# A change to a kernel

A Trainium2 kernel in Tile. Each change is traced through the code before it is run; then its result is given, and at the end why.

## The inputs

From the reference program:

~~~python
D_MODEL = 1024
BATCH = 1
SEQ = 1024
DEPTH = 1
DEC_BATCH = 1
DEC_SEQ = 1024
PAST_LEN = 128
F_WIDTH = D_MODEL
F_GROUPS = 4
F_GROUP_DIM = F_WIDTH // F_GROUPS
H_WIDTH = D_MODEL
H_ORDER = 2
N_DIR = 2
SHORT_CONV = 3
FILT_EMB = 33
FILT_BANDS = (FILT_EMB - 1) // 2
FILT_HIDDEN = 64
N_BRANCH = 2
RMS_EPS = 1e-6
DECAY_TARGET = 1e-2
FAST_DECAY_PCT = 0.3
SLOW_DECAY_PCT = 1.5
PROJ_COLS = 2 * F_WIDTH + (H_ORDER + 1) * H_WIDTH + H_WIDTH + N_BRANCH * D_MODEL
kernel_name = "fourier_hyena_gated_encoder"
_drawn_inputs = setup_inputs
def setup_inputs(seed: int = 0) -> dict:
    key = jax.random.key(seed)
    ks = jax.random.split(key, 20)
    f32 = jnp.float32
    nrm = lambda k, shape, s: jax.random.normal(k, shape, f32) * s
    base_decay = jnp.abs(jnp.linspace(math.log(DECAY_TARGET) / FAST_DECAY_PCT,
                                      math.log(DECAY_TARGET) / SLOW_DECAY_PCT,
                                      H_WIDTH, dtype=f32))
    decay = jnp.broadcast_to(base_decay, (DEPTH, N_DIR, H_ORDER, H_WIDTH))
    decay = decay + nrm(ks[11], (DEPTH, N_DIR, H_ORDER, H_WIDTH), 0.1)
    return {
        "x_prompt": nrm(ks[0], (BATCH, SEQ, D_MODEL), 1.0),
        "x_sample": nrm(ks[1], (DEC_BATCH, DEC_SEQ, D_MODEL), 1.0),
        "g_pre": 1.0 + nrm(ks[2], (DEPTH, D_MODEL), 0.02),
        "w_in": nrm(ks[3], (DEPTH, D_MODEL, PROJ_COLS), D_MODEL ** -0.5),
        "w_short": nrm(ks[4], (DEPTH, SHORT_CONV, 3 * H_WIDTH), SHORT_CONV ** -0.5),
        "filt_w1": nrm(ks[5], (DEPTH, FILT_EMB, FILT_HIDDEN), FILT_EMB ** -0.5),
        "filt_b1": nrm(ks[6], (DEPTH, FILT_HIDDEN), 0.1),
        "filt_freq1": 1.0 + nrm(ks[7], (DEPTH, FILT_HIDDEN), 0.05),
        "filt_w2": nrm(ks[8], (DEPTH, FILT_HIDDEN, FILT_HIDDEN), FILT_HIDDEN ** -0.5),
        "filt_b2": nrm(ks[9], (DEPTH, FILT_HIDDEN), 0.1),
        "filt_freq2": 1.0 + nrm(ks[10], (DEPTH, FILT_HIDDEN), 0.05),
        "filt_w3": nrm(ks[12], (DEPTH, FILT_HIDDEN, N_DIR * H_ORDER * H_WIDTH),
                       FILT_HIDDEN ** -0.5),
        "filt_decay": decay,
        "hyena_d": nrm(ks[13], (DEPTH, H_ORDER, H_WIDTH), 0.1),
        "w_fourier_out": nrm(ks[14], (DEPTH, F_WIDTH, D_MODEL), F_WIDTH ** -0.5),
        "w_hyena_out": nrm(ks[15], (DEPTH, H_WIDTH, D_MODEL), H_WIDTH ** -0.5),
        "b_merge": nrm(ks[16], (DEPTH, N_BRANCH * D_MODEL), 0.01),
        "w_out": nrm(ks[17], (DEPTH, D_MODEL, D_MODEL), D_MODEL ** -0.5),
        "g_post": 1.0 + nrm(ks[18], (DEPTH, D_MODEL), 0.02),
    }
def setup_inputs(seed=0):
    import zlib
    import numpy as np
    out = dict(_drawn_inputs(seed))
    spreads = {}
    factors = {'w_short': 4.295,
     'filt_w1': 6.69,
     'filt_b1': 8.0,
     'filt_freq1': 8.0,
     'filt_w2': 6.327,
     'filt_b2': 8.0,
     'filt_freq2': 8.0,
     'filt_w3': 6.168,
     'filt_decay': 8.0,
     'hyena_d': 3.872,
     'w_hyena_out': 4.272,
     'b_merge': 8.0,
     'g_post': 12.266,
     'w_fourier_out': 3.627}
    for name, (base, spread) in spreads.items():
        noise = np.random.default_rng([zlib.crc32(name.encode()), seed]).standard_normal(out[name].shape)
        drawn = base * np.exp(spread * noise) if base else spread * noise
        out[name] = __import__('jax').numpy.asarray(drawn.astype(out[name].dtype))
    for name, factor in factors.items():
        out[name] = (out[name] * factor).astype(out[name].dtype)
    return out
~~~

## The kernel

This version passes the check below. Parts that the changes do not touch are left out, as marked.

~~~python
import math
from contextlib import ExitStack, contextmanager
import numpy as np
import concourse.bass as bass
import concourse.tile as tile
from concourse import mybir
F32 = mybir.dt.float32
F32R = mybir.dt.float32r
I32 = mybir.dt.int32
AF = mybir.ActivationFunctionType
ALU = mybir.AluOpType
MUL, ADD, SUB = ALU.mult, ALU.add, ALU.subtract
P = 128
D = 1024
L = 1024
# ... lines 16 to 30 left out
def _tables():
# ... lines 32 to 35 left out
    for pi, (f1, hf) in enumerate(PAIRS):
# ... lines 37 to 50 left out
        ct, st = np.cos(ang), np.sin(ang)
# ... lines 52 to 97 left out
    for m in range(4):
        order.append(256 * m + 128 + np.arange(P))
        order.append(256 * m + 127 - np.arange(P))
# ... lines 101 to 118 left out
for _pi, (_f1, _hf) in enumerate(PAIRS):
# ... lines 120 to 124 left out
class Rooms:
    FIRST = ("q", "w3", "t1", "dec", "db", "x", "yl", "yh")
    def __init__(self, first, rest):
        self.first, self.rest = first, rest
    def tile(self, shape, dtype, tag, name, bufs):
        return (self.first if tag in self.FIRST else self.rest).tile(shape, dtype, tag=tag, name=name, bufs=bufs)
class K:
# ... lines 132 to 137 stand in the diff
            self.rounded = nc.scalar.copy(h, src)
        else:
            nc.vector.tensor_copy(h, src)
        self.left = self.sub(eng, l, src, h)
    def stt(self, eng, out, a, s, b, op0=MUL, op1=ADD):
# ... lines 143 to 152 left out
    def mm(self, out, lhsT, rhs, start, stop, shared=False):
        return self.nc.tensor.matmul(out, lhsT, rhs, start=start, stop=stop, skip_group_check=shared)
    def setup(self, ctx):
        tc, nc, a = self.tc, self.nc, self.a
        self.cp = cp = ctx.enter_context(tc.tile_pool(name="cp", bufs=1))
        self.ps = ctx.enter_context(tc.tile_pool(name="ps", bufs=2, space=bass.MemoryType.PSUM))
# ... lines 159 to 163 left out
        self.ident = ld("ident", [P, P], a["c_id"], nc.gpsimd)
# ... lines 165 to 170 left out
        self.ones = cp.tile([P, 2], F32, name="ones")
        nc.gpsimd.memset(self.ones, 1.0)
# ... lines 173 to 185 left out
        self.d_wo = [dt(f"d_wo{k}", [P, D]) for k in range(8)]
# ... lines 187 to 189 left out
    def psum(self, tag, bufs, name, n=512):
        return (self.pm if tag == "mm" else self.ps).tile([P, n], F32, tag=tag, name=name, bufs=bufs)
# ... lines 192 to 237 left out
    def hidden(self, layer, px, pf):
# ... lines 239 to 248 left out
        else:
            h = px.tile([P, 512], F32, tag="eo", name="hd_1", bufs=2)
# ... lines 251 to 256 left out
        p = self.psum("mm", 4, "phd")
        nc.tensor.matmul(p, w, z, start=True, stop=True)
        if layer == 0:
            warm = self.psum("X", 2, "warm")
            for _ in range(WARM):
                nc.tensor.matmul(warm[:, 0:P], self.ident, self.ident, start=True, stop=True)
# ... lines 263 to 267 left out
    def norm(self, b, px, pf):
# ... lines 269 to 272 left out
        for m in range(8):
            x = px.tile([P, D], F32, tag="x", name=f"x{b}_{m}", bufs=3)
            with tc.issue_after(self.stored.ins):
                nc.sync.dma_start(x, a[f"x{b}"][m * P:(m + 1) * P, :])
            sq = px.tile([P, D], F32, tag="xg", name="sq", bufs=2)
            nc.scalar.activation(sq, x, AF.Square, accum_out=ss[:, m:m + 1])
            if m % 4 == 3:
                q = slice(m - 3, m + 1)
                self.rstd(px, rs[:, q], ss[:, q], 4)
                for j in range(m - 3, m + 1):
                    nc.vector.tensor_scalar(dg[:, j], self.ident, rs[:, j:j + 1], None, op0=MUL)
    ROWS = ((0, 7, 1, 6), (2, 5, 3, 4))
    def load_rows(self, h, px, pf):
        for m, t in zip(self.ROWS[h], (("ee0", "ee1", "oo0", "oo1"), ("fA", "fB", None, None))[h]):
            if t:
                x = pf.tile([P, D], F32, tag=t, name=f"x0_{m}", bufs=1)
            else:
                x = px.tile([P, D], F32, tag="x", name=f"x0_{m}", bufs=3)
            self.nc.sync.dma_start(x, self.a["x0"][m * P:(m + 1) * P, :])
            self.xs[m] = x
    def first_half(self, pw, W, fo, px, pf, later, sine):
        nc, tc, a = self.nc, self.tc, self.a
        xs = self.xs = {}
        ss = px.tile([P, 8], F32, tag="ss", name="ss0")
        rs = self.rs = px.tile([P, 8], F32, tag="rs", name="rs0")
        low, root, sq4 = [px.tile([P, 8], F32, name=f"{n}0", bufs=1) for n in ("low", "root", "sqr")]
        fv, we, wo, tp, xg, eo = {}, {}, {}, {}, {}, {}
        pair = lambda t: t.rearrange("p (a b) -> p a b", a=2)
# ... lines 301 to 307 stand in the diff
            we[kp] = px.tile([P, 2, 260], F32, tag="dg", name="wes", bufs=1)
            wo[kp] = pf.tile([P, 2, 256], F32, tag=f"qp{1 - kp % 2}", name="wos", bufs=1)
            for j in range(2):
                w = fv[kp, j]
                self.add("dve", pair(we[kp][:, j]), w[:, :, 0], w[:, :, 1])
                self.sub("dve", pair(wo[kp][:, j]), w[:, :, 0, 0:P], w[:, :, 1, 0:P])
        def cast(kp):
            for i, r in enumerate((we[kp], wo[kp])):
                nc.scalar.copy(W[i][0][:, ks(kp)], r)
        def lows(kp):
            for i, r in enumerate((we[kp], wo[kp])):
                self.sub("dve", W[i][1][:, ks(kp)], r, W[i][0][:, ks(kp)])
        def square(h, j, eng):
            x, o = xs[self.ROWS[h][j]], ss[:, 4 * h + j:4 * h + j + 1]
            if eng == "act":
                nc.scalar.activation(scrap[0], x, AF.Square, accum_out=o)
            else:
                nc.vector.tensor_tensor_reduce(scrap[1], x, x, 1.0, 0.0, MUL, ADD, o)
        def norms(h):
            q = slice(4 * h, 4 * h + 4)
            nc.scalar.activation(root[:, q], ss[:, q], AF.Sqrt, bias=eps, scale=1.0 / D)
            nc.vector.tensor_scalar(low[:, q], ss[:, q], -0.5 / D, -0.5 * RMS_EPS, op0=MUL, op1=ADD)
            nc.vector.reciprocal(rs[:, q], root[:, q])
            self.mul("dve", sq4[:, q], rs[:, q], rs[:, q])
            self.mul("dve", sq4[:, q], sq4[:, q], low[:, q])
            self.stt("dve", rs[:, q], sq4[:, q], 1.5, rs[:, q], ADD, MUL)
        def scale(h, n):
            for j in range(4):
                x, s = xs[self.ROWS[h][j]][:, 512 * n:512 * n + 512], rs[:, 4 * h + j:4 * h + j + 1]
                if j < 2:
                    nc.vector.tensor_scalar(x, x, s, None, op0=MUL)
                else:
                    nc.scalar.mul(x, x, s)
        def trans(h, kp):
            for j in range(2):
                k = 2 * kp + j
                t = tp[h, kp, j] = self.psum("T", 2, "tpx")
                for q, m in enumerate(sorted(self.ROWS[h])):
                    nc.tensor.transpose(t[:, q * P:(q + 1) * P], xs[m][:, k * P:(k + 1) * P], self.ident)
        def evac(h, kp):
            t = xg[h, kp] = px.tile([P, 2, 514], F32, tag="xg", name=f"xg0_{h}{kp}", bufs=2)
            self.cleared = nc.gpsimd.memset(t[:, :, 512 + h:514], 0.0)
            if h:
                nc.scalar.copy(t[:, :, 512:513], fo["r6"][:, ks(kp)].unsqueeze(2))
            for j in range(2):
                k = 2 * kp + j
                nc.scalar.activation(t[:, j, 0:512], tp[h, kp, j], AF.Copy, scale=self.gpre[:, k:k + 1])
# ... lines 355 to 363 stand in the diff
        def fold(h, kp):
            t = xg[h, kp]
            e = eo[h, kp] = px.tile([P, 2, 2, 2, P], F32, tag="eo", name="eo", bufs=2)
            fw = t[:, :, 0:256].rearrange("p k (a r) -> p k r a", r=2)
            bw = t[:, :, 512:256:-1].rearrange("p k (a r) -> p k r a", r=2)
            self.add("dve", e[:, :, 0], fw, bw)
            self.sub("dve", e[:, :, 1], fw, bw)
        def part(n, h, kp):
            t = fo[("eh", "el")[n]][:, ks(kp), :, :, P * h:P * h + P]
            return t.rearrange("p k e r a -> p (k e r) a")
        def high(h, kp):
# ... lines 375 to 446 stand in the diff
        nc.sync.dma_start(xt.rearrange("p m c -> p (m c)"), a["x1c"][k])
        xg = px.tile([P, L + 2], F32, tag="xg", name=f"xg{b}_{k}", bufs=2)
        nc.gpsimd.memset(xg[:, L:L + 2], 0.0)
        for n in range(2):
            tp = self.psum("mm", 4, "tpx")
            for q in range(4):
                m = 4 * n + q
                self.mm(tp[:, q * P:(q + 1) * P], xt[:, m], self.diag[:, m], True, True)
            nc.scalar.activation(xg[:, 512 * n:512 * n + 512], tp, AF.Copy, scale=self.gpre[:, k:k + 1])
        nc.sync.dma_start(self.d_x[b][k], xg[:, 0:L])
        eo = px.tile([P, 2, 2, 256], F32, tag="eo", name="eo", bufs=2)
        fw = xg[:, 0:512].rearrange("p (a r) -> p r a", r=2)
        bw = xg[:, 1024:512:-1].rearrange("p (a r) -> p r a", r=2)
        self.add("dve", eo[:, 0], fw, bw)
        self.sub("pool", eo[:, 1], fw, bw)
        self.split(fo["eh"][:, k], fo["el"][:, k], eo, "dve", "act")
        x5 = fo["x5"][:, k]
        hi = x5[:, b:b + 33:32]
        nc.scalar.copy(hi, xg[:, 512:513].to_broadcast([P, 2]))
        nc.scalar.activation(x5[:, 2 + b:35 + b:32], hi.bitcast(F32), AF.Identity, bias=xg[:, 512:513], scale=-1.0)
    def open_weights(self, pw):
        return [[pw.tile([P, 8, n], F32R, tag=f"{t}{i}", name=f"{t}{i}", bufs=1) for i in range(2)]
                for t, n in (("we", 260), ("wo", 256))]
    def weights(self, pw, W, half, k):
        nc, a = self.nc, self.a
        w = pw.tile([P, 2, 2, 130], F32, tag="wfv", name="wfv", bufs=2)
        nc.sync.dma_start(w.rearrange("p a b c -> p (a b c)"), a["w_fv"][k * P:(k + 1) * P, half])
        we = pw.tile([P, 2, 130], F32, tag="wer", name="wer", bufs=2)
        wo = pw.tile([P, 2, 128], F32, tag="wor", name="wor", bufs=2)
        self.add("dve", we, w[:, :, 0], w[:, :, 1])
        self.sub("pool", wo, w[:, :, 0, 0:128], w[:, :, 1, 0:128])
        for r, t in ((we, W[0]), (wo, W[1])):
            self.split(t[0][:, k], t[1][:, k], r.rearrange("p a b -> p (a b)"), "pool" if r is wo else "dve", "act")
    def mm3(self, out, L_, R_, start, stop):
        self.mm(out, L_[0], R_[0], start, False)
        self.mm(out, L_[0], R_[1], False, False)
        return self.mm(out, L_[1], R_[0], False, stop)
    def pfv(self, p, e, m, k, W, fo):
        r, c0 = m // 2, P * (m % 2)
        self.mm3(p[:, :(260, 256)[e]], (fo["eh"][:, k, e, r, c0:c0 + P], fo["el"][:, k, e, r, c0:c0 + P]),
                 (W[e][0][:, k], W[e][1][:, k]), k == 0, k == 7)
    def operands(self, pf):
        return [[pf.tile([P, 4, n], F32R, tag=f"{t}{i}", name=f"{t}{i}", bufs=1) for i in range(2)]
                for t, n in (("ee", 260), ("oo", 256))]
    def keep(self, made, e, m, p):
        h, l = made[e]
        self.split(h[:, m], l[:, m], p[:, :(260, 256)[e]], "dve", "act")
    def fourier_half(self, b, half, W, fo, px, pf, made=None, begun={}):
        nc = self.nc
        WE, WO = W
        def pair(shape, tag, bufs=1):
            return [pf.tile(shape, F32R, tag=f"{tag}{i}", name=f"{tag}{i}", bufs=bufs) for i in range(2)]
        kept = (0, 2) if made else ()
        made = made or self.operands(pf)
        EE, OO = made
        for e in range(2):
            for m in range(4):
                p = begun.get((e, m))
                if p is None and m not in kept:
                    p = self.psum("mm", 4, f"pfv{e}")
                    for k in range(8):
                        self.pfv(p, e, m, k, W, fo)
                if m not in kept:
                    self.keep(made, e, m, p)
                if e == (b + half == 0):
                    if m == 0:
                        p5 = self.psum("mm", 4, "pfx")[0:36, :260]
                    for k in (2 * m, 2 * m + 1):
                        for i in range(2):
                            self.mm(p5, fo["x5"][:, k], WE[i][:, k], k + i == 0, k + i == 8)
# ... lines 517 to 526 left out
        al = fo["alt"][:, b * 86:b * 86 + 86].unsqueeze(1).to_broadcast([P, 3, 86])
        def stage(np_, data, e, edge, out, tag):
# ... lines 529 to 536 left out
            st = pf.tile([P, 514], F32, tag="sst", name="sst", bufs=1)[0:np_]
# ... lines 538 to 557 left out
        for g in range(2):
# ... lines 559 to 562 left out
            B = pf.tile([P, 1026], F32, tag="fB", name="fB", bufs=1)
# ... lines 564 to 596 left out
    def phase_fourier(self):
        tc, nc, a = self.tc, self.nc, self.a
        with ExitStack() as es:
            self.open_mm(es, "psf")
            px = es.enter_context(tc.tile_pool(name="px", bufs=1, reuse_waits="tile"))
            pw = es.enter_context(tc.tile_pool(name="fw", bufs=1, reuse_waits="tile"))
            pe = es.enter_context(tc.tile_pool(name="fe", bufs=1, reuse_waits="tile"))
            pc = es.enter_context(tc.tile_pool(name="fc", bufs=1, reuse_waits="tile"))
            pf = es.enter_context(tc.tile_pool(name="ff", bufs=1, reuse_waits="tile"))
            fo = {}
            fo["x5"] = pc.tile([P, 8, 36], F32R, name="x5")
# ... lines 608 to 611 left out
            fo["px"] = pc.tile([P, 514], F32R, name="px")
# ... lines 613 to 628 left out
            for b in range(NB):
                fo["eh"] = pe.tile([P, 8, 2, 2, 256], F32R, tag="eh", name="eh")
                fo["el"] = pe.tile([P, 8, 2, 2, 256], F32R, tag="el", name="el")
                made, begun = None, {}
                if b == 0:
                    sine = self.hidden(0, px, pf)
                    W = self.open_weights(pw)
                    made, begun = self.first_half(pw, W, fo, px, pf, later, sine)
# ... lines 637 to 641 left out
                for half in ((0, 1), (1, 0))[b]:
                    if b + half not in (0, 2):
                        W = self.open_weights(pw)
# ... lines 645 to 647 left out
                        behind = self.rounded
                    self.fourier_half(b, half, W, fo, px, pf, made, begun)
                    made, begun = None, {}
                    if (b, half) == (1, 1):
                        self.hidden(1, px, pf)()
    def butterfly(self, ws, xp, xm):
# ... lines 654 to 658 left out
        def split(g, b):
            h = ws.tile([P, 4, P], F32R, tag="bh", name="bh", bufs=2)
            l = ws.tile([P, 4, P], F32R, tag="bl", name="bl", bufs=2)
            self.split(h, l, b, "dve", "act")
            out[g] = (h, l)
# ... lines 664 to 692 left out
    def forward(self, g, pairs, B, name):
        X = self.psum("X", 2, name).rearrange("p (h r c) -> p h r c", h=2, r=2)
        if g == 0:
            for i in range(2):
                for r in range(2):
                    o = (2 * i + r) * P
                    self.mm(X[:, i, r], self.cfw0[:, o:o + P], B[:, 2 * r + i], True, True)
            return X
# ... lines 701 to 705 left out
        for i, pr in enumerate(pairs):
            self.mm3(X[:, i], tab(pr, 0), (h[:, 0:2], l[:, 0:2]), True, False)
            self.mm3(X[:, i], tab(pr, 1), (h[:, 2:4], l[:, 2:4]), False, True)
        return X
    def filter_rates(self, n, ct, ws, behind=None):
# ... lines 711 to 716 left out
        with self.tc.issue_after(behind.ins) if behind else ExitStack():
            nc.scalar.activation(dec, dec, AF.Abs)
        return w3, dec
    def filter_taps(self, n, ct, rates, ws):
# ... lines 721 to 724 left out
        self.split(w3h, w3l, w3, "dve", "act")
        T = [ws.tile([P, 2, 2, 2, P], F32, tag="x", name=f"T{i}", bufs=4) for i in range(2)]
        acc = ws.tile([P, 2, 2, P], F32, tag="yl", name="acc", bufs=2)
        accf = acc.rearrange("p a d c -> p (a d c)")
        for m in range(4):
            ps = self.psum("T", 2, "pft")
            ex = ws.tile([P, 512], F32, tag="yh", name="ex", bufs=2)
            for i in range(2):
                q = 2 * m + i
                s = slice(256 * i, 256 * i + 256)
                self.mm(ps[:, s], self.hid[:, q * P:(q + 1) * P], w3h, True, False)
                self.mm(ps[:, s], self.hid[:, q * P:(q + 1) * P], w3l, False, True)
                nc.scalar.activation(ex[:, s], dec, AF.Exp, scale=self.vec[:, q:q + 1])
            Tm = T[m // 2][:, m % 2].rearrange("p a d c -> p (a d c)")
            self.mul("dve", Tm, ps, ex)
            nc.scalar.activation(ex if m else accf, Tm, AF.Abs)
            if m:
                self.add("dve", accf, accf, ex)
        db = ws.tile([P, P], F32, tag="db", name="db", bufs=1)
        nc.sync.dma_start(db, a["hyena_d"][n, ct].partition_broadcast(P))
        self.add("dve", acc[:, 0], acc[:, 0], acc[:, 1])
        self.add("dve", acc[:, 0, 0], acc[:, 0, 0], acc[:, 0, 1])
# ... lines 747 to 753 stand in the diff
        nc.vector.tensor_scalar(T[1][:, 1, 0, 1], T[1][:, 1, 0, 1], self.vec[:, 8:9], None, op0=MUL)
        return T
    def filter_spectrum(self, n, ct, T, ws):
        nc = self.nc
        E = ws.tile([P, 4, 2, P], F32, tag="t4", name="fE", bufs=2)
        O = ws.tile([P, 4, 2, P], F32, tag="t4", name="fO", bufs=2)
        for h, t in enumerate(T):
            self.add("dve", E[:, 2 * h:2 * h + 2], t[:, :, 0], t[:, :, 1])
            self.sub("dve", O[:, 2 * h:2 * h + 2], t[:, :, 0], t[:, :, 1])
        xp = ws.tile([P, 2, 4, P], F32, tag="q", name="xp", bufs=2)
        xm = ws.tile([P, 2, 4, P], F32, tag="u", name="xm", bufs=1)
        self.add("dve", xp[:, 0], E[:, :, 0], E[:, ::-1, 1])
        self.sub("dve", xm[:, 0], E[:, :, 0], E[:, ::-1, 1])
        self.sub("dve", xp[:, 1], O[:, :, 0], O[:, ::-1, 1])
        self.add("dve", xm[:, 1], O[:, :, 0], O[:, ::-1, 1])
        B = self.butterfly(ws, xp, xm)
        for g, pairs in GROUPS:
            X = self.forward(g, pairs, B[g], "pXf")
# ... lines 772 to 774 left out
            if g:
                nc.scalar.activation(tmp, X, AF.Copy, scale=th(0))
                self.stt("dve", kt[:, 0:6:5], X[:, :, 1], th(1), tmp[:, :, 0])
                self.stt("dve", kt[:, 2], X[:, 1, 0], th(4), tmp[:, 1, 1])
                self.stt("dve", kt[:, 4], X[:, 0, 0], th(1), tmp[:, 0, 1], MUL, SUB)
                self.turned = nc.scalar.mul(kt[:, 1:4:2], kt[:, 0:4:2], -1.0)
            else:
                for i, pr in enumerate(pairs):
                    R, I = X[:, i, 0], X[:, i, 1]
                    th = lambda j: self.th[:, 6 * pr + j:6 * pr + j + 1]
                    nc.scalar.activation(tmp[:, i, 0], R, AF.Copy, scale=th(0))
                    nc.scalar.activation(tmp[:, i, 1], R, AF.Copy, scale=th(3))
                    self.stt("dve", kt[:, 2 * i], I, th(1), tmp[:, i, 0])
                    self.stt("dve", kt[:, 4 + i], I, th(2), tmp[:, i, 1])
                    if i == 0:
                        t2 = ws.tile([P, P], F32, tag="y", name="kt2", bufs=1)
                        nc.scalar.activation(t2, R, AF.Copy, scale=th(4))
# ... lines 792 to 799 left out
    def open_x(self, ctx):
        self.wp = ctx.enter_context(self.tc.tile_pool(name="wp", bufs=1, reuse_waits="tile"))
        self.xp = ctx.enter_context(self.tc.tile_pool(name="xp", bufs=1, reuse_waits="tile"))
    def load_x(self, b, ks=range(8)):
        nc = self.nc
        if 0 in ks:
            self.X = []
        for k in ks:
            self.X.append([])
            for n in range(2):
                t = self.xp.tile([P, 2, 512], F32R, tag=f"x{n}{k}", name=f"x{n}{b}_{k}", bufs=1)
                r = t[:, 1].bitcast(F32)
                nc.sync.dma_start(r, self.d_x[b][k][:, 512 * n:512 * n + 512])
                self.split(t[:, 0], t[:, 1], r, "dve", "act")
                self.X[k].append((t[:, 0], t[:, 1]))
    def inproj(self, sec, mt, b=None):
        nc, a = self.nc, self.a
        ps = self.psum("mm", 2, "pin", L)
        for q in range(2):
            s = slice(512 * q, 512 * q + 512)
# ... lines 820 to 826 left out
            else:
                r = self.wp.tile([P, 512], F32, tag="w", name="wr", bufs=2)
                nc.sync.dma_start(r, a["w_in"][sec, mt][:, s])
                self.split(*parts, r, "pool", "act")
                self.pooled = self.left
# ... lines 832 to 842 stand in the diff
        ps = self.inproj(sec, ct, b)
        out = ws.tile([P, L], F32, tag="u" if sec == 1 else "x", name=name, bufs=1 if sec == 1 else 4)
        w = lambda j: self.wsh[:, ((sec - 1) * 8 + ct) * 3 + j:((sec - 1) * 8 + ct) * 3 + j + 1]
        nc.scalar.activation(out, ps, AF.Copy, scale=w(1))
        self.stt("dve", out[:, 1:L], ps[:, 0:L - 1], w(0), out[:, 1:L])
        self.stt("dve", out[:, 0:L - 1], ps[:, 1:L], w(2), out[:, 0:L - 1])
        return out
    def spill_gate(self, b, sec, ct, ws):
        nc = self.nc
        ps = self.inproj(sec, ct)
        for n in range(2):
            s = slice(512 * n, 512 * n + 512)
            t = self.wp.tile([P, 512], F32, tag="gt", name="gt", bufs=3)
            if sec:
                nc.scalar.copy(t, ps[:, s])
            else:
                f = self.wp.tile([P, 512], F32, tag="gt", name="fz", bufs=3)
                nc.sync.dma_start(f, self.d_fz[b][ct][:, s])
                nc.scalar.activation(t, ps[:, s], AF.Silu)
                self.mul("dve", t, t, f)
            nc.sync.dma_start(self.d_g[b][sec][ct][:, s], t)
    def conv_front(self, u, ws):
        nc = self.nc
        u4 = u.rearrange("p (n s) -> p n s", n=4)
        eo = ws.tile([P, 2, 4, P], F32, tag="t4", name="eo4", bufs=2)
        self.add("dve", eo[:, 0], u4[:, :, P:2 * P], u4[:, :, P - 1::-1])
        self.sub("dve", eo[:, 1], u4[:, :, P:2 * P], u4[:, :, P - 1::-1])
        xt = ws.tile([P, 2, 4, P], F32, tag="t4", name="xt", bufs=2)
        for e in range(2):
            tp = self.psum("T", 2, "tph")
            for q in range(4):
                nc.tensor.transpose(tp[:, q * P:(q + 1) * P], eo[:, e, q], self.ident)
            nc.scalar.copy(xt[:, e].rearrange("p a b -> p (a b)"), tp)
        return self.butterfly(ws, xt, xt)
    def conv_back(self, n, ct, B, ws):
        nc = self.nc
        ci = self.cinv
        T = {}
        for g, pairs in GROUPS:
            X = self.forward(g, pairs, B[g], "pX")
# ... lines 883 to 886 left out
            self.mul("dve", t.rearrange("p k h r c -> p k (h r c)"),
                     X.rearrange("p h r c -> p (h r c)").unsqueeze(1).to_broadcast([P, 2, 512]),
# ... lines 889 to 891 left out
            if g == 0:
                Tp = self.psum("T", 2, "pT0")
# ... lines 894 to 908 left out
            for r in range(2):
                for i, pr in enumerate(pairs):
                    w = (yh[:, i, r], yl[:, i, r])
                    o = IOFF[pr]
                    if r == 0:
                        out = T4[:, 0::3]
                        R = [ci[:, hl, o + P:o + 3 * P].rearrange("p (a b) -> p a b", a=2) for hl in range(2)]
                    else:
                        out = T4[:, 1:3]
                        R = [ci[:, hl, o:o + 2 * P].rearrange("p (a b) -> p a b", a=2) for hl in range(2)]
# ... lines 919 to 949 left out
    def phase_main(self, nct=8, nb=NB, nf=16):
        tc, nc, a = self.tc, self.nc, self.a
        with ExitStack() as es:
            pool = lambda n: es.enter_context(tc.tile_pool(name=n, bufs=1, reuse_waits="tile"))
# ... lines 954 to 980 left out
            for i in range(nf):
# ... lines 982 to 985 left out
                nxt = self.filter_taps((i + 1) % 2, (i + 1) // 2, rates, ws) if i + 1 < nf else None
# ... lines 987 to 989 left out
                taps = nxt
# ... lines 991 to 996 left out
                if 12 <= i < 15:
                    s = slice((i - 12) * INVW // 3, (i - 11) * INVW // 3)
                    nc.gpsimd.dma_start(self.cinv[:, :, s], a["c_inv"][:, :, s])
            self.branches(nb, nct, ws, mi)
    def branches(self, nb, nct, ws, mi):
        tc, nc = self.tc, self.nc
        steps = []
        for b in range(nb):
            steps.append((b, 0, 0))
            for c in range(1, nct):
                steps += [(b, 0, c), (b, 1, c - 1)]
            steps.append((b, 1, nct - 1))
        plain = list(self.PLAIN)
        Z, X, G = {}, {}, {}
        def front(i):
            b, n, c = steps[i]
            src = self.conv(1, c, ws, "v", b) if n == 0 else Z.pop(c)
            return self.conv_front(src, ws)
        def gates(i):
            b, n, c = steps[i]
            x = self.conv(2 + n, c, ws, f"x{n + 1}", b)
            if n and b == 0:
                early = c < NH
                ps = None if early else self.inproj(4, c)
                sg = [self.wp.tile([P, 512], F32, tag="gt", name="sg", bufs=3) for q in range(2)]
                for q in range(2):
                    s = slice(512 * q, 512 * q + 512)
                    if early:
                        nc.sync.dma_start(sg[q], self.d_g[0][4][c][:, s])
                    else:
                        nc.scalar.activation(sg[q], ps[:, s], AF.Silu)
                G[i] = sg, early
            X[i] = x
        def close(i):
            if i in G:
                sg, early = G.pop(i)
                for q in range(2):
                    s = slice(512 * q, 512 * q + 512)
                    if early:
                        with tc.issue_after(self.rounded.ins):
# ... lines 1037 to 1043 stand in the diff
                nxt = front(i + 1)
                gates(i + 1)
                if i + 2 < len(steps) and steps[i + 2][0] != steps[i + 1][0]:
                    self.load_x(steps[i + 2][0])
            y = self.conv_back(n, c, B, ws)
            close(i + 1)
            B = nxt
            for _ in range({4: 1, 3: 1, 2: 2, 1: 2}.get(len(steps) - i, 0)):
                self.spill_gate(b, *plain.pop(), ws)
            z = self.gate(n, c, y, X.pop(i))
            if self.due:
                mark = mi.tile([P, 1], F32R, tag="mark", name="mark", bufs=1)
                with tc.issue_after(nc.gpsimd.tensor_copy(mark, z[:, 0:1]).ins):
# ... lines 1057 to 1063 left out
        with tc.issue_after(self.ended.ins):
            for sec, c in plain:
                self.spill_gate(1, sec, c, ws)
    def times(self, p, A, B, first):
        for k in range(4):
            h, l = A[0][:, k], A[1][:, k]
            for j, (w, x) in enumerate(((h, B[k][0]), (h, B[k][1]), (l, B[k][0]))):
                m = self.mm(p, w, x, first and k + j == 0, k + j == 5, True)
                if k + j == 0:
                    self.tc.keep_in_program_order(m)
    def sums(self, s, r):
        self.sub("dve", s[:, 0::2], r[:, 0:2], r[:, 1::2])
        self.stt("dve", s[:, 1], s[:, 0], -1.0, r[:, 3], MUL, SUB)
        self.add("dve", s[:, 3], s[:, 1], r[:, 2])
    PLAIN = [(5, 0), (5, 1), (6, 0), (6, 1), (5, 2), (5, 3), (6, 2), (6, 3)]
    def block_sums(self, r, u, k, rows):
# ... lines 1080 to 1085 left out
        for q, j in enumerate((0, 2, 3, 1)):
            self.nc.sync.dma_start(self.d_t[u][j][:, k], r[q])
    def weight_sums(self):
        nc, a = self.nc, self.a
        out = []
        def put(d, src, **how):
            out.append(lambda: nc.gpsimd.dma_start(d, src, **how))
        for n, w in enumerate(("w_fo", "w_ho")):
# ... lines 1094 to 1111 left out
    def phase_tail(self):
        tc, nc, a = self.tc, self.nc, self.a
        wp, xp = self.wp, self.xp
# ... lines 1115 to 1117 left out
        flat = lambda t: t.rearrange("p a b -> p (a b)")
        tri = lambda t: t.rearrange("p (a b) -> p a b", a=4)
        with ExitStack() as es:
            pool = lambda n: es.enter_context(tc.tile_pool(name=n, bufs=1, reuse_waits="tile"))
            self.open_mm(es, "psg")
            gs, gw, gr, gt, op = pool("gs"), pool("gw"), pool("gr"), pool("gt"), pool("op")
            def cell(pool, tag, name, dtype=F32):
                return pool.tile([P, 2, 512], dtype, tag=tag, name=name, bufs=1)
# ... lines 1126 to 1200 left out
            R, W, blocks, G = {}, {}, {}, {}
# ... lines 1202 to 1238 left out
            def load_w(i):
                n, p = i // 14, i % 14 // 2
                tags = SLOT[i % 5]
                h, l = [cell(gw if t[0] == "s" else xp, t, "w" + q, F32R) for t, q in zip(tags, "hl")]
                W[2 * i] = h, l
                nc.sync.dma_start(flat(l).bitcast(F32), flat(self.d_s[n % 2][p][:, i % 2 * 2:i % 2 * 2 + 2]))
# ... lines 1245 to 1307 left out
            for i in range(END // 2):
                s = 2 * i
                at(s - 7 if i > 3 else (-6, -6, -6, 2)[i] if i < 4 else 2, load_w, i)
# ... lines 1311 to 1318 left out
            Z = {}
            def load_own(nm, room):
                Z[nm] = []
                for k in range(4):
                    t = cell(xp, room.format(k + 4 * (nm == "B22")), f"o{nm}{k}", F32R)
                    nc.sync.dma_start(t[:, 1].bitcast(F32), self.d_wo[4 * (nm != "B11") + k][:, 512 * (nm == "B22"):512 * (nm == "B22") + 512])
                    Z[nm].append(t)
# ... lines 1326 to 1328 left out
            def round_t(t, k):
                v = t[:, 1, 2 * k:2 * k + 2]
                self.split(t[:, 0, 2 * k:2 * k + 2], v, v.bitcast(F32), "dve", "act")
# ... lines 1332 to 1334 left out
            def round_z(nm, k):
                t = Z[nm]
                if nm[0] == "B":
                    self.split(t[k][:, 0], t[k][:, 1], t[k][:, 1].bitcast(F32), "dve", "act")
                else:
                    round_t(t, k)
            for nm, room, t in (("B11", "x1{}", 60), ("B21", "x0{}", 98), ("B22", "x1{}", 110)):
# ... lines 1342 to 1352 left out
            for t in (95, 98, 106, 108):
                at(t, lambda: ahead.append(next(prep)))
            def step(t):
                for v in sorted(x for x in todo if x <= t):
                    for f, args in todo.pop(v):
                        with tc.issue_after(newest(act)), tc.issue_after(newest(dve)):
                            f(*args)
            def newest(kind):
                return next(i for i in reversed(nc.cur_bb.bb.instructions) if i.engine == kind)
            def pinned(f, *args):
# ... lines 1363 to 1375 stand in the diff
                row.update(b=b, at=where, x=x, o=o, ss=ss)
                return dict(row)
            def half_row(j, n, p, q, op2, end=False):
                s = slice(512 * n, 512 * n + 512)
                o, ss = cur["o"][j], cur["ss"]
                sq = gw.tile([P, 512], F32, tag="f", name="sq", bufs=2)
# ... lines 1382 to 1390 left out
            def close(j, n, halves, rs):
                s = slice(512 * n, 512 * n + 512)
                o = cur["o"][j]
                self.stt("dve", o[:, s], halves[n], rs, cur["x"][j][:, s], MUL, ADD)
                nc.sync.dma_start(a[f"y{cur['b']}"][cur["at"][j]:cur["at"][j] + P, s], o[:, s])
            def finish():
                s1 = op.tile([P, 2], F32, tag="s2", name="s1", bufs=2)
                rs = op.tile([P, 2], F32, tag="rs2", name="rs", bufs=2)
                ss = cur["ss"]
                nc.vector.tensor_tensor(s1, ss[:, :, 0], ss[:, :, 1], op=ADD)
                self.rstd(op, rs, s1, 2)
                for j in range(2):
                    for n in (1, 0):
                        close(j, n, (cur["o"][j][:, 0:512], cur["o"][j][:, 512:1024]), rs[:, j:j + 1])
            def begin_norm(j, n):
                c = op.tile([P, 2], F32, tag="nb", name="nb", bufs=2)
                nc.vector.tensor_scalar(c[:, 0:1], cur["ss"][:, j, n:n + 1], 1.0 / D, RMS_EPS, op0=MUL, op1=ADD)
                nc.vector.tensor_scalar(c[:, 1:2], c[:, 0:1], -0.5, None, op0=MUL)
                return c
            def end_norm(j, n, c, halves):
                t = op.tile([P, 4], F32, tag="ne", name="ne", bufs=2)
                root, m, y, rs = [t[:, q:q + 1] for q in range(4)]
                ss = cur["ss"]
                nc.scalar.activation(root, ss[:, j, n:n + 1], AF.Sqrt, bias=c[:, 0:1], scale=1.0 / D)
                nc.vector.tensor_scalar(m, ss[:, j, n:n + 1], -0.5 / D, c[:, 1:2], op0=MUL, op1=ADD)
# ... lines 1416 to 1423 left out
            act, dve = self.rounded.ins.engine, self.left.ins.engine
            for j, q in order:
                load_t(rooms[q], 0, int(j[1]) - 1)
            Y = {"B11": [self.X[k][0] for k in range(4)], "B21": [self.X[4 + k][0] for k in range(4)],
                 "B22": [self.X[4 + k][1] for k in range(4)]}
# ... lines 1429 to 1437 left out
            def part2(out, job, A, Y, pa, pb, m1):
# ... lines 1439 to 1447 left out
                out(job, 1, 1, pc, v, SUB)
                yield pc, u
            pa, pb, m1 = first(A, Y, "T", 2)
            with tc.issue_after(self.copied.ins):
# ... lines 1452 to 1454 left out
            for i, job in enumerate(gates):
                end = i + 1 == len(gates)
                p2 = part2(gate_out, job, A, Y, pa, pb, m1)
                for t in (-3, -2, -1):
                    made = next(p2)
                    if end:
                        step(t)
                pc, u = made
                A_, pa_ = A, pa
                if not end:
                    A = prepared("g", *gates[i + 1])
                    pa, pb, m1 = first(A, Y)
                    if 2 <= i < 6:
                        r = [cell(xp, f"x1{2 * (i % 2) + j}", f"ws{j}") for j in range(2)]
# ... lines 1469 to 1472 left out
                else:
                    act, dve = self.rounded.ins.engine, self.left.ins.engine
# ... lines 1475 to 1478 left out
                gate_out(job, 0, 1, pa_, None, None)
# ... lines 1480 to 1482 left out
                gate_out(job, 1, 0, pc, u, SUB)
# ... lines 1484 to 1489 left out
            Y = {j: pairs(z) if j[0] == "B" else quad(z) for j, z in Z.items()}
            pa, pb, m1 = first(A, Y)
            with tc.issue_after(self.copied.ins):
# ... lines 1493 to 1495 left out
                list(prep)
                for k in range(4):
                    round_z("B22", k)
                for k in range(2):
                    round_z("T4", k)
# ... lines 1501 to 1507 stand in the diff
                    t = op.tile([P, 4], F32, tag="ne", name="ne", bufs=2)
                    nc.scalar.activation(t[:, 0:1], cur["ss"][:, 0, 0:1], AF.Sqrt)
                A_, pa_ = A, pa
                if not final:
                    A = prepared("o", *rows[i + 1])
                    pa, pb, m1 = first(A, Y)
                else:
                    pd = self.psum("mm", 4, "pg")
# ... lines 1516 to 1519 left out
                    end_norm(1, 0, c1, (og, cur["o"][1][:, 512:1024]))
                self.times(pa_, A_["s4"], Y["B22"], False)
                out(job, 0, 1, pa_, None, None)
                if final:
                    end_norm(0, 1, c0, (cur["o"][0][:, 0:512], cur["o"][0][:, 512:1024]))
                    break
                self.times(pc, A_["22"], Y["T4"], False)
                out(job, 1, 0, pc, u, SUB)
                finish()
def _chan_order():
    o = []
    for g in range(4):
        o.append(256 * g + np.arange(P))
        o.append(256 * g + np.concatenate([[128], 256 - np.arange(1, P)]))
    return np.concatenate(o)
def _arrange(inp):
# ... lines 1536 to 1538 left out
    o["x1"] = A(inp["x_sample"][0])
    o["x1c"] = A(inp["x_sample"][0].reshape(8, P, 8, P).transpose(2, 1, 0, 3).reshape(8, P, 1024))
    w = inp["w_in"][0]
    g = w[:, :D].reshape(D, 2, 2, 256)
    fv = np.zeros((D, 2, 2, 2, 130), np.float32)
    fv[:, :, :, 0, 0:129] = g[..., 0:129]
    fv[:, :, :, 0, 129] = g[..., 128]
    fv[:, :, :, 1, 1:128] = g[..., 255:128:-1]
    o["w_fv"] = A(fv.reshape(D, 2, 520))
    co = _chan_order()
    secs = [w[:, D + co]] + [w[:, 1024 * i:1024 * i + 1024] for i in range(2, 8)]
# ... lines 1550 to 1595 left out
~~~

## The check

Each version is built for the chip and then run in the instruction-level simulator with its race detector on. The run must end, and the outputs must be finite and agree with the reference within bounds. A version can fail by a data race, a semaphore race, a deadlock, NaN or inf, wrong values, a read of memory that it has not written, or a refusal by the build. The simulator fills memory that was never written with NaN and refuses most reads of bytes that still belong to an earlier tile. Tile gives a tile its slot at its first write; tiles of one tag take their slots in the order in which the code first writes them, while other ready work may be reordered; a deadlock over slots is found when the kernel is built.

## Change 1, to the kernel above

~~~diff
--- before.py
+++ after.py
@@ -132,6 +132,7 @@
     def __init__(self, tc, a, dbg=None):
         self.tc, self.nc, self.a = tc, tc.nc, a
         self.dbg = dbg or {}
+        self.behind = None
     def split(self, h, l, src, eng="pool", heng="act"):
         nc = self.nc
         if heng == "act":
@@ -301,7 +302,12 @@
         ks = lambda kp: slice(2 * kp, 2 * kp + 2)
         def load_w(kp):
             for j in range(2):
-                w = fv[kp, j] = pw.tile([P, 2, 2, 130], F32, tag="wfv", name="wfv", bufs=2)
+                if kp == 1:
+                    t = px.tile([P, D], F32, tag=("x", "eo")[j], name=f"wf1{j}", bufs=(3, 2)[j])
+                    w = t[:, 0:520].rearrange("p (a b c) -> p a b c", a=2, b=2)
+                else:
+                    w = pw.tile([P, 2, 2, 130], F32, tag="wfv", name="wfv", bufs=2)
+                fv[kp, j] = w
                 k = 2 * kp + j
                 nc.sync.dma_start(w.rearrange("p a b c -> p (a b c)"), a["w_fv"][k * P:(k + 1) * P, 0])
         def sums(kp):
@@ -355,9 +361,6 @@
                 d = self.d_x[0][k].rearrange("p (a b) -> p a b", b=256)
                 self.stored = nc.sync.dma_start(d[:, 1:3] if h else d[:, 0::3], t[:, j, 0:512].rearrange("p (a b) -> p a b", a=2))
             nc.scalar.copy(fo["r5" if h else "r6"][:, ks(kp)].unsqueeze(2), t[:, :, 256:257])
-            if h and kp == 3:
-                r5 = fo["r5"].unsqueeze(2).to_broadcast([P, 8, 2])
-                self.split(fo["x5"][:, :, 0:33:32], fo["x5"][:, :, 2:35:32], r5, "dve", "act")
             with tc.issue_after(self.cleared.ins):
                 for t, src in later[4 * h + kp]:
                     nc.gpsimd.dma_start(t, src)
@@ -375,72 +378,124 @@
             nc.scalar.copy(part(0, h, kp), eo[h, kp].rearrange("p k e r a -> p (k e r) a"))
         def rest(h, kp):
             self.left = self.sub("dve", part(1, h, kp), eo[h, kp].rearrange("p k e r a -> p (k e r) a"), part(0, h, kp))
-        def products(p, kp):
-            for k in (2 * kp, 2 * kp + 1):
-                for (e, m), q in p.items():
-                    self.pfv(q, e, m, k, W, fo)
-        def sumsof(h, tags):
-            return {(e, m): self.psum(*tags[e], f"pfv{e}") for e in range(2) for m in (h, 2 + h)}
+        def products(h, kp, es=(0, 1)):
+            ms = (h, 2 + h)
+            for e in es:
+                a = lambda i, k, m: fo[("eh", "el")[i]][:, k, e, m // 2, P * (m % 2):P * (m % 2) + P]
+                for k in (2 * kp, 2 * kp + 1):
+                    for m in ms:
+                        for i in range(2):
+                            self.mm(p[e, m], a(0, k, m), W[e][i][:, k], k + i == 0 and (e == 0 or m == h), False, e == 1)
+            for e in es:
+                a = lambda i, k, m: fo[("eh", "el")[i]][:, k, e, m // 2, P * (m % 2):P * (m % 2) + P]
+                for k in (2 * kp, 2 * kp + 1):
+                    for m in ms:
+                        self.mm(p[e, m], a(1, k, m), W[e][0][:, k], False, k == 7, e == 1)
+        def sumsof(h):
+            for m in (h, 2 + h):
+                p[0, m] = self.psum("mm", 4, "pfv0")[:, 0:260]
+            t = self.psum("X", 2, "pfv1")
+            for i in range(2):
+                p[1, 2 * i + h] = t[:, 256 * i:256 * i + 256]
+        def warm(n):
+            t = p[0, 0]
+            for i in range(n):
+                self.mm(t[:, 0:P], self.ident, self.ident, True, True)
         eps = px.tile([P, 1], F32, name="eps", bufs=1)
         nc.gpsimd.memset(eps, RMS_EPS)
         self.load_rows(0, px, pf)
         load_w(0)
         self.load_rows(1, px, pf)
-        scrap = [px.tile([P, D], F32, tag="eo", name=f"scrap{i}", bufs=2) for i in range(2)]
+        scrap = [fo[t][:, 7].rearrange("p a b c -> p (a b c)") for t in ("eh", "el")]
+        load_w(1)
         with self.in_order():
             nc.scalar.activation(root[:, 0:1], self.ones[:, 0:1], AF.Sqrt)
             for j in range(4):
                 square(0, j, "act" if j < 3 else "dve")
             norms(0)
             scale(0, 0)
-            scrap[0] = px.tile([P, D], F32, tag="x", name="scrap2", bufs=3)
             trans(0, 0)
-            square(1, 0, "act")
+            scale(0, 1)
+            p = {}
+            sumsof(0)
+            sumsof(1)
             sums(0)
-            load_w(1)
             evac(0, 0)
             cast(0)
             fold(0, 0)
             high(0, 0)
+            trans(0, 1)
+            evac(0, 1)
             lows(0)
             rest(0, 0)
-            p = sumsof(0, [("mm", 4)] * 2)
-            made = None
-            steps = [(h, kp) for h in range(2) for kp in range(4)]
-            for i, (h, kp) in enumerate(steps):
-                nxt = steps[i + 1] if i < 7 else None
-                if nxt == (0, 2):
-                    scale(0, 1)
-                elif nxt and nxt[0] and nxt[1] in (0, 2):
-                    scale(1, nxt[1] // 2)
-                if nxt:
-                    trans(*nxt)
-                    evac(*nxt)
-                products(p, kp)
-                if i < 3:
-                    square(1, 1 + i, "act")
-                    sums(kp + 1)
-                    if kp < 2:
-                        load_w(kp + 2)
-                    cast(kp + 1)
-                if nxt:
-                    fold(*nxt)
-                    if i == 2:
-                        norms(1)
-                    high(*nxt)
-                    if not nxt[0]:
-                        lows(nxt[1])
-                    rest(*nxt)
-                if i == 3:
-                    made = self.operands(pf)
-                    for e in range(2):
-                        for m in (0, 2):
-                            self.keep(made, e, m, p[e, m])
-                    p = sumsof(1, [("X", 2), ("mm", 4)])
-                if i == 5:
-                    sine()
-        self.opened = self.left
-        return made, p
+            warm(14)
+            products(0, 0)
+            square(1, 0, "act")
+            sums(1)
+            load_w(2)
+            cast(1)
+            fold(0, 1)
+            high(0, 1)
+            for j in (1, 2, 3):
+                square(1, j, "act")
+            lows(1)
+            rest(0, 1)
+            norms(1)
+            scale(1, 0)
+            products(0, 1)
+            trans(1, 0)
+            evac(1, 0)
+            sums(2)
+            load_w(3)
+            trans(1, 1)
+            fold(1, 0)
+            high(1, 0)
+            evac(1, 1)
+            rest(1, 0)
+            trans(0, 2)
+            cast(2)
+            products(1, 0)
+            fold(1, 1)
+            high(1, 1)
+            evac(0, 2)
+            lows(2)
+            rest(1, 1)
+            products(1, 1)
+            scale(1, 1)
+            sums(3)
+            fold(0, 2)
+            high(0, 2)
+            trans(1, 2)
+            rest(0, 2)
+            evac(1, 2)
+            cast(3)
+            trans(0, 3)
+            products(0, 2)
+            fold(1, 2)
+            high(1, 2)
+            evac(0, 3)
+            rest(1, 2)
+            lows(3)
+            products(1, 2)
+            fold(0, 3)
+            high(0, 3)
+            trans(1, 3)
+            rest(0, 3)
+            evac(1, 3)
+            self.opened = self.left
+            products(0, 3)
+            fold(1, 3)
+            high(1, 3)
+            rest(1, 3)
+            r5 = fo["r5"].unsqueeze(2).to_broadcast([P, 8, 2])
+            self.split(fo["x5"][:, :, 0:33:32], fo["x5"][:, :, 2:35:32], r5, "dve", "act")
+            products(1, 3)
+            made = self.operands(pf)
+            for e in range(2):
+                for m in (0, 2):
+                    self.keep(made, e, m, p[e, m])
+            sine()
+        return made, {q: t for q, t in p.items() if q[1] % 2}
     def xtile(self, b, k, px, fo):
         nc, a = self.nc, self.a
         xt = px.tile([P, 8, P], F32, tag="x", name=f"xk{b}_{k}", bufs=3)
@@ -747,7 +802,7 @@
         sm = acc[:, 0, 0]
         pn = self.psum("T", 2, "pn")
         nc.tensor.matmul(pn[:, 0:P], self.ones[:, 0:1].to_broadcast([P, P]), sm, start=True, stop=True)
-        nc.tensor.matmul(pn[:, P:P + 2], sm, self.ones[:, 0:2], start=True, stop=True)
+        self.normed = nc.tensor.matmul(pn[:, P:P + 2], sm, self.ones[:, 0:2], start=True, stop=True)
         nc.vector.reciprocal(self.invn[:, n * 8 + ct:n * 8 + ct + 1], pn[:, P:P + 1])
         self.mul("dve", db, pn[:, 0:P], db)
         self.stt("dve", T[0][:, 0, 1, 0], db, self.vec[:, 9:10], T[0][:, 0, 1, 0])
@@ -832,11 +887,12 @@
                 if kept:
                     for t, k in zip(parts, kept):
                         nc.gpsimd.dma_start(k[:, s], t.bitcast(F32))
-            for n in range(2):
-                for kk in range(4):
-                    k = 4 * q + kk
-                    s = slice(512 * n, 512 * n + 512)
-                    self.mm3(ps[:, s], (h[:, kk], l[:, kk]), self.X[k][n], k == 0, k == 7)
+            with self.tc.issue_after(self.behind.ins) if q and self.behind else ExitStack():
+                for n in range(2):
+                    for kk in range(4):
+                        k = 4 * q + kk
+                        s = slice(512 * n, 512 * n + 512)
+                        self.mm3(ps[:, s], (h[:, kk], l[:, kk]), self.X[k][n], k == 0, k == 7)
         return ps
     def conv(self, sec, ct, ws, name, b):
         nc = self.nc
@@ -1037,7 +1093,9 @@
                             nc.scalar.activation(sg[q], sg[q], AF.Silu)
                     self.mul("dve", X[i][:, s], X[i][:, s], sg[q])
         B = front(0)
+        self.behind = self.normed
         gates(0)
+        self.behind = None
         for i, (b, n, c) in enumerate(steps):
             nxt = None
             if i + 1 < len(steps):
@@ -1363,13 +1421,13 @@
                 with tc.issue_after(newest(act)), tc.issue_after(newest(dve)):
                     f(*args)
             row = {}
-            def open_rows(job):
+            def open_rows(job, own=False):
                 u, t = job
                 b, half = u // 2, u % 2
                 where = [512 * half + P * (t + j) for j in range(2)]
                 x, o = [], []
                 for j in range(2):
-                    x.append(flat(cell(gw, f"st{j}", "xr")))
+                    x.append(flat(cell(xp, f"x1{j}", "xr") if own else cell(gw, f"st{j}", "xr")))
                     nc.sync.dma_start(x[j], a[f"x{b}"][where[j]:where[j] + P, :])
                     o.append(flat(cell(xp, f"x0{4 + 2 * (t // 2) + j}", "o")))
                 ss = op.tile([P, 2, 2], F32, tag="ss", name="ss", bufs=2)
@@ -1501,7 +1559,7 @@
             Y["T4"] = quad(Z["T4"])
             for i, job in enumerate(rows):
                 final = i + 1 == len(rows)
-                cur = open_rows(job)
+                cur = open_rows(job, final)
                 out = lambda job, j, n, p, q, op2: half_row(j, n, p, q, op2)
                 pc, u = list(part2(out, job, A, Y, pa, pb, m1))[-1]
                 if i + 2 == len(rows):
~~~

### Trace

1. Hunks in order.
   - `__init__` adds `self.behind = None`.
   - `load_w`: for kp=1 the weights go to px tags "x" and "eo" instead of "wfv".
   - `evac` loses the r5→x5 split.
   - `products`/`sumsof` are rewritten. e=0 sums take four "mm" banks; e=1 sums share "X" banks, two 256-column groups each. `warm` writes `p[0, 0]`.
   - `scrap` becomes `eh[:,7]` and `el[:,7]`. The step loop becomes a flat order, with x5 split, keeps and `sine()` last.
   - `filter_taps` stores `self.normed`.
   - `inproj` orders its q=1 matmuls after `self.behind`, which is set around `gates(0)`.
   - `open_rows(job, own)`: the final row's x moves from gw "st0"/"st1" to xp "x10"/"x11".

2. PSUM slots. "mm" has 4 bufs: `p[0,0]`, `p[0,2]`, `p[0,1]`, `p[0,3]`. "X" has 2: h=0 and h=1. "T" has 2. Does `phd` from `hidden(0)`, also "mm", block the fourth sum, given `sine()` now runs last? The old code wrote four "mm" sums at i=0, before `sine()` at i=5, inside the same `in_order`. Had `sine` been the reader of `phd`, that build would have stuck; so `phd` is freed earlier. The `warm` X tile of `hidden` has no visible reader and frees after its writes. No cycle.

3. Written-bits in the shared X bank. h=0, k=0: m=0, i=0 has `k + i == 0 and (e == 0 or m == h)` true, so it starts; the Trainium skill (PSUM) says this clears bits over the whole 2 KiB bank. m=0, i=1 accumulates. Then m=2, i=0 carries no start and its columns 256:512 have clear bits: overwrite, then i=1 adds. Does any later start hit this bank? k=1: k+i≥1, none. h=1 starts in the other X tile. Middle trip kp=2, k=4,5: all accumulate. Last, kp=3: second loop k=7 stops each m. Each sum gets hi·Whi, hi·Wlo, lo·Whi for eight k, equal to `mm3`. Column mapping: `p[1, 2*i+h]` gives m=h at 0:256 and m=2+h at 256:512. Correct.

4. `warm(14)` puts identity products in `p[0,0][:, 0:128]`. The next write to that tile is k=0, i=0 with start on 260 columns, which discards them. PE matmuls land in order. Closed.

5. Two engines on one X bank: `keep` of (1,0) has the DVE subtract reading columns 0:256 while ACT's copy for (1,2) would read 256:512, a collision in hardware. Both are views of one tile, and the framework serialises two engines on one bank of a tensor, so the pair is ordered. The odd-m keeps at e=1 in `fourier_half` are the same case.

6. "T" tiles, two per `trans`. Order: trans00, evac00, trans01, evac01, trans10, evac10, trans11, evac11, trans02, evac02, trans12, evac12, trans03, evac03, trans13, evac13. Each `trans` follows the previous `evac`; no engine-order cycle.

7. "xg", bufs 2: tile n needs the fold of tile n-2. evac10 needs fold00, earlier. evac11 needs fold01, earlier. evac02 needs fold10, which stands before evac11. evac12 needs fold11; evac03 needs fold02; evac13 needs fold12, which stands before evac03. All hold. r6 for evac(1,kp) is written by evac(0,kp) first in every case.

8. "eo", bufs 2: wf11, eo00, then eo01 can take eo00's slot after rest00, and eo10 that of wf11 after `sums(1)`, its reader, which stands just before fold01. eo11 needs rest01; eo02 needs rest10; eo12 needs rest11; eo03 needs rest02; eo13 needs rest12. All earlier. "x", bufs 3: load_rows(1) takes two, wf10 the third. Its 520 columns fit in 1024, and 2·2·130=520.

9. "wfv": load_w(2) follows sums(0); load_w(3) follows sums(2). "dg", bufs 1: sums1 after lows0, sums2 after lows1, sums3 after lows2. qp1/qp0 alternate.

10. Operands before products: (0,1) after cast1, lows1, rest01. (1,0) after rest10. (1,1) after rest11. (0,2) after cast2, lows2, rest02. (1,2) after rest12. (0,3) after cast3, lows3, rest03. (1,3) after rest13. Scaling: scale(0,1) before trans02; scale(1,0) after norms(1), before trans10; scale(1,1) before trans12. `norms(1)` follows squares 1,0 to 1,3.

11. scrap in eh/el row 7: 2·2·256=1024, contiguous. Output is F32R, the `accum_out` stays F32 in `ss`. Could the junk reach a product? Row k=7 is rewritten, each P half by high/rest(0,3) or (1,3) before the k=7 products that read it; tracked WAW. ACT and DVE already write F32R in `split`.

12. x5: r5 is complete after evac(1,3); the split follows it, and `p5` reads x5 in `fourier_half` afterwards. `made` takes ee/oo slots after trans03, the last reader of rows 0,1,6,7. `begun` holds (e,1),(e,3), with widths 260 and 256 as `keep` slices. The p5 "mm" slot is free by the earlier keeps.

13. `self.opened` is now rest(0,3)'s subtract; its users are left out. It is an earlier DVE point, so only scheduling freedom changes. `later[4 * h + kp]` now runs in order 0,1,4,5,2,6,3,7; its destinations are left out.

14. `behind`: the NoSync edge runs from an already emitted PE matmul to later PE matmuls. `normed` depends only on earlier-emitted work, not on "mm" or on the `h` and `l` tiles, which the held q=1 matmuls occupy. No loop. It is reset to None after `gates(0)`.

15. Final row x in x10/x11. These hold B11 (`room "x1{}"`, k 0..3), sized [P,2,512] alike. Is B11 still needed? `first(A, Y)` for the final row is emitted before `open_rows`; the part2 lines are left out. Should part2 read B11, the DMA waits for those matmuls. Printed readers of x are only in `close`/`end_norm` at the end, so matmuls never wait for it. "o" tiles live in x04..x07 and B22 in x14..x17. No overlap.

16. Weighing: nothing printed fails. The riskiest new access is the unstarted (1,2+h) group in a shared X bank, closed by the start of m=h coming first and by `m == h` limiting starts. The remaining risk lies in the unseen `opened` users, `later`, and `sine`. The forecast is a pass.

Verdict before the run: it passes the check (chance of passing: 82 in 100).

### Result

The version passed the check.

## Why change 1 passed

A near version was refused by the build:

~~~text
ValueError: Not enough space for pool "ff" with 42.53125 kb per partition, max_allocated=0 in MemoryType.SB. There was 38.5 kb per partition left
  Pool allocated at kernel.py:656
  line 1647, in kernel: _body(tc, a)
  line 1625, in _body: with ExitStack() as ctx:
~~~

From that version to this one:

~~~diff
--- before.py
+++ after.py
@@ -303,5 +303,10 @@
         def load_w(kp):
             for j in range(2):
-                w = fv[kp, j] = pw.tile([P, 2, 2, 130], F32, tag="wfv", name="wfv", bufs=4)
+                if kp == 1:
+                    t = px.tile([P, D], F32, tag=("x", "eo")[j], name=f"wf1{j}", bufs=(3, 2)[j])
+                    w = t[:, 0:520].rearrange("p (a b c) -> p a b c", a=2, b=2)
+                else:
+                    w = pw.tile([P, 2, 2, 130], F32, tag="wfv", name="wfv", bufs=2)
+                fv[kp, j] = w
                 k = 2 * kp + j
                 nc.sync.dma_start(w.rearrange("p a b c -> p (a b c)"), a["w_fv"][k * P:(k + 1) * P, 0])
@@ -381,10 +386,10 @@
                     for m in ms:
                         for i in range(2):
-                            self.mm(p[e, m], a(0, k, m), W[e][i][:, k], k + i == 0 and (e == 0 or m == h), False)
+                            self.mm(p[e, m], a(0, k, m), W[e][i][:, k], k + i == 0 and (e == 0 or m == h), False, e == 1)
             for e in es:
                 a = lambda i, k, m: fo[("eh", "el")[i]][:, k, e, m // 2, P * (m % 2):P * (m % 2) + P]
                 for k in (2 * kp, 2 * kp + 1):
                     for m in ms:
-                        self.mm(p[e, m], a(1, k, m), W[e][0][:, k], False, k == 7)
+                        self.mm(p[e, m], a(1, k, m), W[e][0][:, k], False, k == 7, e == 1)
         def sumsof(h):
             for m in (h, 2 + h):
@@ -402,5 +407,6 @@
         load_w(0)
         self.load_rows(1, px, pf)
-        scrap = [px.tile([P, D], F32, tag="eo", name=f"scrap{i}", bufs=2) for i in range(2)]
+        scrap = [fo[t][:, 7].rearrange("p a b c -> p (a b c)") for t in ("eh", "el")]
+        load_w(1)
         with self.in_order():
             nc.scalar.activation(root[:, 0:1], self.ones[:, 0:1], AF.Sqrt)
@@ -411,5 +417,4 @@
             trans(0, 0)
             scale(0, 1)
-            load_w(1)
             p = {}
             sumsof(0)
@@ -424,5 +429,4 @@
             lows(0)
             rest(0, 0)
-            scrap[0] = px.tile([P, D], F32, tag="x", name="scrap2", bufs=3)
             warm(14)
             products(0, 0)
@@ -521,5 +525,5 @@
     def weights(self, pw, W, half, k):
         nc, a = self.nc, self.a
-        w = pw.tile([P, 2, 2, 130], F32, tag="wfv", name="wfv", bufs=4)
+        w = pw.tile([P, 2, 2, 130], F32, tag="wfv", name="wfv", bufs=2)
         nc.sync.dma_start(w.rearrange("p a b c -> p (a b c)"), a["w_fv"][k * P:(k + 1) * P, half])
         we = pw.tile([P, 2, 130], F32, tag="wer", name="wer", bufs=2)
~~~

The tightest place is SBUF in `phase_fourier`. Pool "ff" opens last, after "px", "fw", "fe" and "fc", so growth in "fw" comes out of what is left for it.

A "wfv" slot is 2·2·130·4 = 2080 B per partition. The near version asked for `bufs=4` in both `load_w` and `weights`, two slots or 4160 B (4.0625 KiB) more. The message gives 42.53125 wanted and 38.5 left, short by 4.03125 KiB (4128 B). Going back to `bufs=2` leaves 42.5625, so "ff" fits, by this count with 32 B to spare. The deciding rule is the message's: a pool must fit in what remains.

What keeps kp=1's prefetch without those slots is `tag=("x", "eo")[j]`. Both tags already have 4096 B slots, `[P, D]`, and keep `bufs` 3 and 2, so "px" does not grow. `load_rows(1)` takes two "x" slots and this is the third. With `scrap` moved into `fo[t][:, 7]`, "eo" holds only wf11 before fold(0,0), and `sums(1)` reads it before fold(1,0) takes the slot.

The near version also lacked the shared flag `e == 1` on the two groups in one "X" bank. Its build was refused for lack of space, so that run does not show whether the group check would refuse the missing flag.

On a chip. No chip run of this version is shown, and a pass in the simulator leaves that open.

The trace in hindsight. The forecast was right. Step 8 decided most: it places wf10 and wf11 in existing "x" and "eo" slots and finds the reader of wf11. It never says that this keeps the pools from growing, and no step adds up SBUF, where by the count above 32 B remain.

Step 3 proves the bits but does not name the `skip_group_check` argument that the shared bank uses.

Step 15 is loose in "Printed readers of x are only in `close`/`end_norm`": the one printed reader of `cur["x"]` is in `close`, and the printed lines of `end_norm` read `ss` and `c`, while its other lines are left out.

Step 2 infers when `phd` is freed from the old order; steps 2, 13 and 15 rest on left-out lines (`sine`, users of `opened`, `later`, part2). The pass settles those doubts for the checker.

To carry over. When a change adds prefetch tiles in a kernel whose last SBUF pool nearly fills the space, multiply slot bytes by any change in `bufs` and compare with the room left; tiles put under existing tags of equal or larger size cost nothing, but then, once the tag's `bufs` slots are all held, the last access of an earlier holder must come first.
